# A change to a kernel

A Trainium2 kernel in Tile. Each change is traced through the code before it is run; then its result is given, and at the end why.

## The inputs

From the reference program:

~~~python
D_MODEL = 1024
BATCH = 1
SEQ = 256
DEPTH = 2
CHUNK = 64
D_MIX = D_MODEL
POOL_WINDOWS = (2, 4, 8, 16)
N_POOL_GROUPS = len(POOL_WINDOWS)
D_POOL = D_MIX // 4
POOL_GC = D_POOL // N_POOL_GROUPS
D_SGU = D_MIX // 2
SGU_HEADS = 4
SGU_HD = D_SGU // SGU_HEADS
SGU_BLOCK = 128
D_CONV = D_MIX - D_POOL - D_SGU
CONV_W = 3
D_IN = D_POOL + 2 * D_SGU + 3 * D_CONV
SPLITS = (D_POOL, D_POOL + D_SGU, D_POOL + 2 * D_SGU, D_POOL + 2 * D_SGU + D_CONV, D_POOL + 2 * D_SGU + 2 * D_CONV)
D_FF = (7 * D_MODEL) // 2
N_EXPERTS = 8
TOP_K = 2
N_DENSE = (DEPTH + 1) // 2
N_MOE = DEPTH // 2
EPS = 1e-6
Q_BLOCK = 128
D_MIX_2 = D_MODEL
N_HEADS = 8
QK_NOPE = 64
QK_ROPE = 32
QK_DIM = QK_NOPE + QK_ROPE
V_DIM = 64
Q_LORA = 384
KV_LORA = 256
ATTN_W = N_HEADS * V_DIM
CONV_W_2 = D_MIX_2 - ATTN_W
CONV_K = 31
D_FF_2 = 2816
ROPE_THETA = 10000.0
IN_COLS = Q_LORA + KV_LORA + QK_ROPE + 2 * CONV_W_2
_drawn_inputs = setup_inputs
def setup_inputs(seed=0):
    out = dict(first_inputs(seed))
    for name, value in second_inputs(seed + 1).items():
        if name != "x":
            out[name + "_2"] = value
    return out
def setup_inputs(seed=0):
    import zlib
    import numpy as np
    out = dict(_drawn_inputs(seed))
    spreads = {}
    factors = {'sgu_ln_b': 2.846,
     'router_b': 3.614,
     'ffn1_norm_2': 4.349,
     'mix_norm_2': 4.208,
     'q_latent_norm_2': 8.0,
     'kv_latent_norm_2': 8.0,
     'q_norm_2': 8.0,
     'k_norm_2': 8.0,
     'conv_ln_g_2': 4.111,
     'conv_ln_b_2': 4.411,
     'ffn2_norm_2': 5.109}
    for name, (base, spread) in spreads.items():
        noise = np.random.default_rng([zlib.crc32(name.encode()), seed]).standard_normal(out[name].shape)
        drawn = base * np.exp(spread * noise) if base else spread * noise
        out[name] = __import__('jax').numpy.asarray(drawn.astype(out[name].dtype))
    for name, factor in factors.items():
        out[name] = (out[name] * factor).astype(out[name].dtype)
    return out
~~~

## The kernel

This version passes the check below. Parts that the changes do not touch are left out, as marked.

~~~python
from collections import deque
from contextlib import ExitStack, nullcontext
import numpy as np
import concourse.bass as bass
import concourse.tile as tile
from concourse import mybir
from concourse._compat import with_exitstack
F32 = mybir.dt.float32
F32R = mybir.dt.float32r
BF16 = mybir.dt.bfloat16
AF = mybir.ActivationFunctionType
ALU = mybir.AluOpType
AX = mybir.AxisListType
PSUM = bass.MemoryType.PSUM
D = 1024
EPS = 1e-6
T = 256
NE = 8
F1 = 3584
F2 = 2816
HEADS = 8
QK = 96
TAPS = 31
SPLIT = 26
UNIT = 2048
RAW = 4
SLOTS = 96
GROUPS = SLOTS // 32
HL = 3
MORE = 2
LAG = 1
STAGES = ("mix0", "ffn0", "mix1", "moe", "f1_0", "mla0", "f2_0", "f1_1", "mla1", "f2_1")
def blocks_of(f):
    return [(f0, min(512, f - f0)) for f0 in range(0, f, 512)]
def moe_order():
    return [(e, b) for e in range(NE) for b in range(F1 // 512)]
# ... lines 37 to 57 left out
    before = np.broadcast_to(np.tril(np.ones((NE, NE), np.float32), -1).reshape(1, -1), (128, 64))
# ... lines 59 to 64 left out
    def add(key, ws, r0, rn, c0, cn, woven=1):
        ws = ws if isinstance(ws, list) else [ws]
        k = rn // 128 if woven > 1 else len(ws) * rn // 128
        plan.append((key, here[0], here[1], k, cn * len(ws) if woven > 1 else cn, [(*w, r0, rn, c0, cn) for w in ws], woven))
        here[1] += 1
    def cols(key, w, c0, cn, rows, cut):
        for i, r0 in enumerate(range(0, rows, cut)):
            add((key, i), w, r0, min(cut, rows - r0), c0, cn)
    def plan_ffn(key, gate, up, down, f):
        bl = blocks_of(f)
        def dn(b):
            for i in range(bl[b][1] // 256):
                add(((key, "d", b), i), down, bl[b][0] + i * 256, 256, 0, D)
        for b, (f0, w) in enumerate(bl):
            cols((key, "gu", b), [gate, up], f0, w, D, 128 * 1024 // w)
            if b:
                dn(b - 1)
        dn(len(bl) - 1)
    def plan_moe():
        seq = moe_order()
        def dn(e, b):
            for i in range(2):
                add(((("moe", e), "d", b), i), ("moe_w_down", (0, e)), b * 512 + i * 256, 256, 0, D)
        for i, (e, b) in enumerate(seq):
            for j in range(4):
                add(((("moe", e), "gu", b), j), [("moe_w_gate", (0, e)), ("moe_w_up", (0, e))], j * 256, 256, b * 512, 512, 4)
            if i >= LAG:
                dn(*seq[i - LAG])
        for s in seq[-LAG:]:
            dn(*s)
    def plan_mix(l):
        w = ("w_in", (l,))
        cols(("v", l), w, 768, 512, D, 512)
        cols(("a", l), w, 0, 256, D, D)
        cols(("gx", l), w, 1536, 512, D, 512)
        cols(("gb", l), w, 1280, 256, D, D)
        cols(("u", l), w, 256, 512, D, 512)
        for i, r in enumerate((0, 768, 256, 512)):
            add((("wo", l), i), ("w_out", (l,)), r, 256, 0, D)
    def plan_mla(l):
        w = ("w_in_2", (l,))
        cols(("ca", l), w, 672, 512, D, 512)
        cols(("cg", l), w, 1184, 512, D, 512)
        cols(("cq", l), w, 0, 384, D, 512)
        cols(("ck", l), w, 384, 288, D, 512)
        for i in range(2):
            add((("uq", l), i), ("w_uq_2", (l,)), 0, 384, 384 * i, 384)
        add((("ukv", l), 0), ("w_ukv_2", (l,)), 0, 256, 0, D)
        for i in range(4):
            add((("wo2", l), i), ("w_out_2", (l,)), 256 * i, 256, 0, D)
# ... lines 115 to 143 left out
class Stream:
    def __init__(self, tc, raw, hl, plan, arrays):
        self.last = None
        self.arrays = arrays
        self.tc, self.nc, self.raw, self.hl, self.plan = tc, tc.nc, raw, hl, plan
        self.loaded = self.cut = self.taken = 0
        self.tiles, self.parts = {}, {}
        self.free = deque((self.whole, len(plan)) for _ in range(RAW))
    def whole(self, pool=None, tag="raw", bufs=RAW):
        t = (pool or self.raw).tile([128, UNIT], F32, tag=tag, name="raw", bufs=bufs)
        return [t]
    def source(self, i):
        _, stage, u, k, n, *_ = self.plan[i]
        return self.arrays[f"w_{stage}"][u * 128:(u + 1) * 128, :k * n]
    def after(self):
        last = self.last
        here = last is not None and any(i is last for i in self.nc.cur_bb.bb.instructions)
        return self.tc.issue_after(last) if here else nullcontext()
# ... lines 162 to 177 left out
    def extend(self, places):
        self.free.extend(places)
        self.load()
    def ahead(self, upto):
        while self.cut < min(upto + 1, len(self.plan)) and self.plan[self.cut][1] != "moe":
# ... lines 183 to 186 left out
            h = self.hl.tile([128, UNIT], F32R, tag="wh", name="wh")
            l = self.hl.tile([128, UNIT], F32R, tag="wl", name="wl")
# ... lines 189 to 198 left out
    def hold(self, key):
        i = self.taken
        assert self.plan[i][0] == key and i == self.cut, (self.plan[i][0], key)
        self.load(i + 1)
        ts, place = self.tiles.pop(i)
        w = UNIT // len(ts)
        self.cut += 1
        self.taken += 1
        def cols(k, c, n):
            at = k * D + c
            return ts[at // w][:, at % w:at % w + n]
        return cols, place
    def give(self, units):
        for _, place in units:
            self.free.append(place)
        self.load()
    def take(self, key, more=2):
        i = self.taken
        assert self.plan[i][0] == key, (self.plan[i][0], key)
        self.ahead(i + more)
        self.taken += 1
        return self.parts.pop(i)
@with_exitstack
def model(ctx, tc, A, out, stages=STAGES):
    nc = tc.nc
    X_IN = A["x"]
    const = ctx.enter_context(tc.tile_pool(name="const", bufs=1))
    raw = ctx.enter_context(tc.tile_pool(name="raw", bufs=RAW))
    hlp = ctx.enter_context(tc.tile_pool(name="hl", bufs=HL))
    xp = ctx.enter_context(tc.tile_pool(name="xt", bufs=4))
    sm = ctx.enter_context(tc.tile_pool(name="small", bufs=6))
    tp = ctx.enter_context(tc.tile_pool(name="tmp", bufs=2))
    mm = ctx.enter_context(tc.tile_pool(name="mm", bufs=4, space=PSUM))
    acc = ctx.enter_context(tc.tile_pool(name="acc", bufs=4, space=PSUM))
    plan, ends = weight_plan(stages)
    moe_end = ends.get("moe")
    W = Stream(tc, raw, hlp, plan, A)
    X = [const.tile([128, D], F32, name=f"X{t}") for t in range(2)]
    c0 = const.tile([128, 512], F32, name="c0")
    nc.sync.dma_start(X[0], X_IN[0, 0:128, :])
    ident, tri, iota = (c0[:, i * 128:(i + 1) * 128] for i in range(3))
    before = c0[:, 384:448]
    cossin = c0[:, 448:512].rearrange("p (t c) -> p t c", t=2)
    mhalf = const.tile([128, 8], F32, name="mhalf")
    nc.gpsimd.memset(mhalf, -0.5)
    nc.scalar.activation(sm.tile([128, 8], F32, tag="s8", name="s8", bufs=8), mhalf, AF.Square)
    gcol = {"both": (const.tile([128, 16], F32, name="both"), 0, 8)}
    def load_rows(names, pool, tag, e, bufs=1):
        n = sum(k for _, k in names)
        p = pool.tile([128, 512], F32, tag=tag, name="rows", bufs=bufs)[:, :128]
        g = const.tile([128, n], F32, name="g_" + names[0][0])
# ... lines 250 to 255 left out
        def turn():
            ps = mm.tile([128, 512], F32, tag="mm", name="ps")
            nc.tensor.transpose(ps[:, :n], p[:n], ident[:n, :n])
            nc.vector.tensor_copy(g, ps[:, :n])
# ... lines 260 to 266 left out
    def gain(nm, l):
        g, r, n = gcol[nm]
        return g[:, r + l * n:r + (l + 1) * n]
    qkg = const.tile([QK, 4], F32, name="qkg")
    cw = const.tile([128, 2, 4, TAPS], F32, name="cw")
    def parameters(pool):
# ... lines 273 to 278 left out
        p = pool.tile([128, 512], F32, tag="rows2", name="rows")[:, :128]
        e.dma_start(p[0:2, :QK], A["q_norm_2"])
        e.dma_start(p[2:4, :QK], A["k_norm_2"])
        c = pool.tile([128, 512], F32, tag="rows3", name="taps")[:2 * TAPS]
        e.dma_start(c, A["conv_w_2"].rearrange("l k c -> (l k) c"))
        def turn():
# ... lines 285 to 288 left out
            ps = mm.tile([128, 512], F32, tag="mm", name="ps")
# ... lines 290 to 292 left out
            ps = mm.tile([128, 512], F32, tag="mm", name="ps")
# ... lines 294 to 297 left out
    if stages[0] != "mix0":
        with tc.tile_pool(name="rows", bufs=1) as pool:
            parameters(pool)()
    def bank(tag="mm"):
        p = mm if tag == "mm" else acc
        return p.tile([128, 512], F32, tag=tag, name=tag)
    def small(w=1):
        return sm.tile([128, w], F32, tag=f"s{w}", name=f"s{w}", bufs={1: 12, 8: 8}.get(w, 4))
    def rstd_of(ms, w=1):
        r = small(w)
        nc.gpsimd.tensor_scalar(r, ms, EPS, None, ALU.add)
        nc.gpsimd.tensor_tensor(r, r, mhalf[:, :w], op=ALU.pow)
        return r
    def mean_square(src, w, scale=None):
        ms = small()
        junk = tp.tile([128, D], F32, tag="junk", name="junk", bufs=1)
        nc.scalar.activation(junk[:, :w], src, AF.Square, scale=float(w) ** -0.5 if scale is None else scale, accum_out=ms)
        return ms
    def mul(outs, sh, sl, ks, part, first, last):
        h, l = part
        n = len(ks)
        for i, k in enumerate(ks):
            for o, (a, b), *r in outs:
                j = i + (r[0] if r else 0)
                nc.tensor.matmul(o, sh[:, k, :], h[:, j, a:b], start=first and i == 0, stop=False)
                nc.tensor.matmul(o, sh[:, k, :], l[:, j, a:b], start=False, stop=False)
            for o, (a, b), *r in outs:
                nc.tensor.matmul(o, sl[:, k, :], h[:, i + (r[0] if r else 0), a:b], start=False, stop=last and i == n - 1)
    def turn4(srcs, tag="mm"):
        ps = bank(tag)
        for j, s in enumerate(srcs):
            nc.tensor.transpose(ps[:, j * 128:(j + 1) * 128], s, ident)
        return ps[:, :len(srcs) * 128].rearrange("p (c t) -> p c t", t=128)
    def cut2(oh, ol, ps, g=None):
        n = ps.shape[1]
        src = ps
        if g is not None:
            src = tp.tile([128, 4, 128], F32, tag="t32", name="t32")[:, :n]
            nc.vector.tensor_tensor(src, ps, g.unsqueeze(2).to_broadcast([128, n, 128]), op=ALU.mult)
        nc.scalar.activation(oh, src, AF.Copy)
        nc.vector.tensor_tensor(ol, src, oh.bitcast(F32), op=ALU.subtract)
    def xt():
        x = xp.tile([128, 2, 8, 128], F32R, tag="x", name="xhl")
        return [x[:, 0], x[:, 1]]
    def quarters(dt, shape=(4, 128)):
        a = tp.tile([128, 2, 2, *shape], dt, tag="ghl", name="ghl")
        return [[a[:, i, t] for t in range(2)] for i in range(2)]
    class Norm:
        def __init__(self, g, post=None):
            self.g, self.post = g, post
            self.h, self.l, self.r = {}, {}, {}
        def turn(self, t):
            self.h[t], self.l[t] = xt()
            for j in range(2):
                ps = turn4([X[t][:, (4 * j + i) * 128:(4 * j + i + 1) * 128] for i in range(4)])
                cut2(self.h[t][:, 4 * j:4 * j + 4], self.l[t][:, 4 * j:4 * j + 4], ps, self.g()[:, 4 * j:4 * j + 4])
            r = rstd_of(mean_square(X[t], D))
            if self.post is not None:
                nc.vector.scalar_tensor_tensor(X[t], X[t], r, self.post, ALU.mult, ALU.mult)
                q = rstd_of(mean_square(X[t], D))
                nc.gpsimd.tensor_tensor(r, r, q, op=ALU.mult)
            self.r[t] = r
    class Last:
        def __init__(self, post=None):
            self.post = post
        def turn(self, t):
            cs = [slice(j * 512, (j + 1) * 512) for j in range(2)]
            if self.post is not None:
                a, b = (mean_square(X[t][:, c], 512, D ** -0.5) for c in cs)
                r = small()
                nc.gpsimd.tensor_scalar(r, a, b, EPS, ALU.add, ALU.add)
                nc.gpsimd.tensor_tensor(r, r, mhalf[:, :1], op=ALU.pow)
            for c, e in zip(cs, (nc.sync, nc.scalar)):
                if self.post is not None:
                    nc.vector.scalar_tensor_tensor(X[t][:, c], X[t][:, c], r, self.post[:, c], ALU.mult, ALU.mult)
                e.dma_start(out[0, t * 128:(t + 1) * 128, c], X[t][:, c])
    def residual(t, y, f=None):
        for j in range(2):
            xs = X[t][:, j * 512:(j + 1) * 512]
            if f is None:
                nc.vector.tensor_tensor(xs, y[t][j], xs, op=ALU.add)
            else:
                nc.vector.scalar_tensor_tensor(xs, y[t][j], f, xs, ALU.mult, ALU.add)
    def halves(y, t):
        return [(y[t][j], (j * 512, (j + 1) * 512)) for j in range(2)]
    def finish(keys, y, sh, sl, ks, nout, f=None, first=False):
        u = W.take(keys[0], 1)
        v = W.take(keys[1], 0)
        mul(halves(y, 0), sh[0], sl[0], ks[0], u, first, False)
        mul(halves(y, 0), sh[0], sl[0], ks[1], v, False, True)
        residual(0, y, f)
        mul(halves(y, 1), sh[1], sl[1], ks[0], u, first, False)
        nout.turn(0)
        W.ahead(W.taken + 1)
        for o in [[o] for o in halves(y, 1)] if isinstance(nout, Last) else [halves(y, 1)]:
            mul(o, sh[1], sl[1], ks[1], v, False, True)
        residual(1, y, f)
    def begin(keys, nin, n):
        ps = [bank(), bank()]
        u = W.take(keys[0], 1)
        v = W.take(keys[1], 0)
        for t in range(2):
            mul([(ps[t][:, :n], (0, n))], nin.h[t], nin.l[t], range(4), u, True, False)
            if t == 0:
                nin.turn(1)
                W.ahead(W.taken)
                mul([(ps[0][:, :n], (0, n))], nin.h[0], nin.l[0], range(4, 8), v, False, True)
        mul([(ps[1][:, :n], (0, n))], nin.h[1], nin.l[1], range(4, 8), v, False, True)
        return ps
    def project(key, parts, nin, n, kmap, tag="mm"):
        ps = [bank(tag), bank(tag)]
        for i in range(parts):
            u = W.take((key, i))
            for t in range(2):
                mul([(ps[t][:, :n], (0, n))], nin.h[t], nin.l[t], kmap[i], u, i == 0, i == parts - 1)
        return ps
    K2 = [range(0, 4), range(4, 8)]
    K1 = [range(0, 8)]
    def ffn(key, f, nin, nout, half=None):
        bl = blocks_of(f)
        nb = len(bl)
        y, gh, gl, g32 = [], {}, {}, {}
        def gate_up(b, between=lambda: None):
# ... lines 421 to 423 left out
            def part(t, i, u):
                if t not in ps:
                    ps[t] = [bank(), bank()]
                mul([(p[:, :w], (0, w), j * n) for j, p in enumerate(ps[t])], nin.h[t], nin.l[t], range(i * n, (i + 1) * n), u, i == 0, (i + 1) * n == 8)
# ... lines 428 to 444 left out
            g32[b] = [tp.tile([128, 512], F32, tag="g32", name="g32", bufs=4) for _ in range(2)]
# ... lines 446 to 449 left out
        def turn_g(b, tag="mm"):
            w = bl[b][1] // 128
            g = g32.pop(b)
            gh[b], gl[b] = quarters(F32R)
            for t in range(2):
                ps = turn4([g[t][:, i * 128:(i + 1) * 128] for i in range(w)], tag)
                cut2(gh[b][t][:, :w], gl[b][t][:, :w], ps)
        def down(b, i):
            if not y:
                y.extend([bank("acc") for _ in range(2)] for _ in range(2))
            u = W.take(((key, "d", b), i))
            for t in range(2):
                mul(halves(y, t), gh[b][t], gl[b][t], range(2 * i, 2 * i + 2), u, b == 0 and i == 0, False)
        for b in range(nb):
            gate_up(b, (lambda: turn_g(0, "acc")) if b == 1 else lambda: None)
            if b:
                down(b - 1, 0)
                turn_g(b)
                if b < nb - 1:
                    down(b - 1, 1)
        if bl[-1][1] == 512:
            down(nb - 2, 1)
            finish([((key, "d", nb - 1), i) for i in range(2)], y, gh[nb - 1], gl[nb - 1], [range(0, 2), range(2, 4)], nout, half)
        else:
            cat = [[Two(a[b1][t], a[b2][t]) for t in range(2)] for a in (gh, gl) for b1, b2 in [(nb - 2, nb - 1)]]
            finish([((key, "d", nb - 2), 1), ((key, "d", nb - 1), 0)], y, cat[0], cat[1], [range(2, 4), range(4, 6)], nout, half)
    class Two:
        def __init__(self, a, b):
            self.a, self.b = a, b
        def __getitem__(self, i):
            p, k, c = i
            return self.a[p, k, c] if k < 4 else self.b[p, k - 4, c]
    def mixer1_const(l, pool):
        c = {}
        c["c1"] = pool.tile([128, 2048], F32, name="c1")
        nc.sync.dma_start(c["c1"], A["cst1"])
        for nm, key, w in (("lg", "sgu_ln_g", 512), ("lb", "sgu_ln_b", 512), ("ps", "pool_scale", 256)):
            c[nm] = pool.tile([128, w], F32, name=nm)
            nc.sync.dma_start(c[nm], A[key][l][None, :].to_broadcast([128, w]))
        c["cw"] = pool.tile([128, 3, 256], F32, name="cw1")
        for k in range(3):
            nc.sync.dma_start(c["cw"][:, k], A["conv_w"][l, k][None, :].to_broadcast([128, 256]))
        c["pw"] = pool.tile([128, 2, 128], F32, name="pw")
# ... lines 493 to 496 left out
        c["bs"] = pool.tile([4, 128], F32, name="bs")
        nc.sync.dma_start(c["bs"], A["sgu_b"][l])
        c["ws"] = pool.tile([128, 4, 128], F32, name="ws")
        nc.sync.dma_start(c["ws"], A["sgu_w"][l].rearrange("h i j -> i h j"))
        return c
    def mixer1(l, nin, nout, c, pool):
# ... lines 503 to 505 left out
        def group(t, src, w, k0):
            r = rstd_of(mean_square(src, w))
            n = w // 128
            s = tp.tile([128, 512], F32, tag="gn", name="gn")
            nc.vector.tensor_scalar(s[:, :w], src, r, None, ALU.mult)
            return lambda: cut2(yh[t][:, k0:k0 + n], yl[t][:, k0:k0 + n],
                                turn4([s[:, i * 128:(i + 1) * 128] for i in range(n)]), gain("group_g", l)[:, k0:k0 + n])
        ps_v = begin([(("v", l), i) for i in range(2)], nin, 512)
        vn = []
        for t in range(2):
            v = tp.tile([128, 512], F32, tag="g32", name="vn", bufs=4)
# ... lines 517 to 543 left out
        wsT = pool.tile([128, 4, 128], F32, name="wsT")
# ... lines 545 to 547 left out
        bsT = pool.tile([128, 4], F32, name="bsT")
# ... lines 549 to 588 left out
        for t in range(2):
# ... lines 590 to 592 left out
            m = tp.tile([128, 512], F32, tag="g32", name="mixed", bufs=4)
# ... lines 594 to 618 left out
    def mla_const(l, pool):
        c = {}
        c["rg"] = pool.tile([128, 2, 32], F32, name="rg")
        for i, nm in enumerate(("q_norm_2", "k_norm_2")):
            nc.sync.dma_start(c["rg"][:, i], A[nm][l, 64:96][None, :].to_broadcast([128, 32]))
        c["neg"] = pool.tile([1, 64], BF16, name="neg")
        nc.gpsimd.memset(c["neg"], -1e30)
        c["low"] = pool.tile([1, 128], BF16, name="low")
        nc.gpsimd.memset(c["low"][:, 0:64], 1.0)
        nc.gpsimd.memset(c["low"][:, 64:128], 0.0)
        c["rot"] = pool.tile([128, 2, 2, 4, 16], F32, name="rot")
# ... lines 630 to 635 left out
        c["uT"] = pool.tile([128, 4, T + TAPS - 1], F32, name="uT")
        nc.gpsimd.memset(c["uT"][:, :, 0:TAPS - 1], 0.0)
        return c
    def rope(dst, src, rot, n):
        a, b = src[:, :, 0:16], src[:, :, 16:32]
        w = [rot[:, j].unsqueeze(1).to_broadcast([128, n, 16]) for j in range(4)]
        t1, t2, t3 = (tp.tile([128, 8, 16], F32, tag=f"rp{i}", name=f"rp{i}", bufs=1)[:, :n] for i in range(3))
        e = nc.gpsimd
        e.tensor_tensor(t1, a, w[0], op=ALU.mult)
        e.tensor_tensor(t2, b, w[1], op=ALU.mult)
        e.tensor_tensor(t3, a, w[2], op=ALU.mult)
        e.tensor_tensor(dst[:, :, 0:16], t1, t2, op=ALU.subtract)
        e.tensor_tensor(t1, b, w[3], op=ALU.mult)
        e.tensor_tensor(dst[:, :, 16:32], t3, t1, op=ALU.add)
    def mla(l, nin, nout, c, pool):
# ... lines 651 to 654 left out
        for t in range(2):
            b = tp.tile([128, 512], F32, tag="g32", name="ug", bufs=4)
# ... lines 657 to 659 left out
        cv = [pool.tile([128, T], F32, name=f"cv{i}") for i in range(4)]
        def tap(i, k):
            src = uT[:, i, k:k + T]
            w = cw[:, l, i, k:k + 1]
            if k == 0:
                nc.vector.tensor_scalar(cv[i], src, w, gain("conv_b_2", l)[:, i:i + 1], ALU.mult, ALU.add)
            else:
                nc.vector.scalar_tensor_tensor(cv[i], src, w, cv[i], ALU.mult, ALU.add)
        def pe_conv(i, k0):
            ps = bank("acc")
            for k in range(k0, TAPS):
                d = pool.tile([128, 128], F32, tag="diag", name="diag", bufs=4)
                nc.scalar.activation(d, ident, AF.Copy, scale=cw[:, l, i, k:k + 1])
                nc.tensor.matmul(ps[:, :T], d, uT[:, i, k:k + T], start=k == k0, stop=k == TAPS - 1)
            if k0:
                nc.vector.tensor_tensor(cv[i], ps[:, :T], cv[i], op=ALU.add)
            else:
                nc.scalar.activation(cv[i], ps[:, :T], AF.Identity, bias=gain("conv_b_2", l)[:, i:i + 1])
# ... lines 678 to 694 left out
        for t in range(2):
            s = tp.tile([128, 512], F32, tag="g32", name="cq", bufs=4)[:, :384]
# ... lines 697 to 703 left out
        for t in range(2):
            s = pool.tile([128, 288], F32, name=f"ck{t}")
# ... lines 706 to 708 left out
        for t in range(2):
            s = lat["k", t][0][:, 256:288]
            rp = tp.tile([128, 1, 32], F32, tag="rpk", name="rpk")
# ... lines 712 to 719 left out
        q_sb = [pool.tile([128, HEADS, QK], F32, tag="qk", name="q", bufs=2) for t in range(2)]
        kv = [pool.tile([128, HEADS, 128], F32, name=f"kv{t}") for t in range(2)]
# ... lines 722 to 736 left out
        for t in range(2):
            sq = tp.tile([128, D], F32, tag="junk", name="junk", bufs=1)[:, :768].rearrange("p (h d) -> p h d", h=8)
# ... lines 739 to 745 left out
        qT = [pool.tile([QK, 4, T], F32, name=f"qT{j}") for j in range(2)]
        kT = [pool.tile([QK, 4, T], F32, name=f"kT{j}") for j in range(2)]
        def heads_T(dst, src, g, t):
            for j in range(2):
                ps = bank()
                for h in range(4):
                    nc.tensor.transpose(ps[:QK, h * 128:(h + 1) * 128], src[:, 4 * j + h, :], ident)
                nc.scalar.activation(dst[j][:, :, t * 128:(t + 1) * 128], ps[:QK].rearrange("p (h t) -> p h t", h=4),
                                     AF.Copy, scale=qkg[:, 2 * g + l:2 * g + l + 1])
        for t in range(2):
            heads_T(qT, q_sb[t], 0, t)
            sk = tp.tile([128, D], F32, tag="junk", name="junk", bufs=1)[:, :512].rearrange("p (h d) -> p h d", h=8)
# ... lines 758 to 763 left out
            k = pool.tile([128, HEADS, QK], F32, tag="qk", name="k", bufs=2)
# ... lines 765 to 769 left out
        for t in range(2):
# ... lines 771 to 774 left out
            for h0 in range(0, HEADS, per):
# ... lines 776 to 785 left out
                p = tp.tile([128, 512], F32, tag="gn", name="gn")
# ... lines 787 to 791 left out
                pT = tp.tile([128, 4, 128], F32, tag="t32", name="t32")
# ... lines 793 to 799 left out
            b = tp.tile([128, 512], F32, tag="g32", name="at", bufs=4)
# ... lines 801 to 810 left out
        with tc.high_priority(offset=100):
            css = quarters(F32)[0]
            for t in range(2):
# ... lines 814 to 820 left out
                b = tp.tile([128, 512], F32, tag="g32", name="cn", bufs=4)
                nc.vector.tensor_scalar(b, ps, ag[:, 0:1], r, ALU.subtract, ALU.mult)
                ps = turn4([b[:, i * 128:(i + 1) * 128] for i in range(4)])
                s = css[t]
                for i in range(4):
                    nc.scalar.activation(s[:, i], ps[:, i], AF.Silu, scale=gain("conv_ln_g_2", l)[:, i:i + 1], bias=gain("conv_ln_b_2", l)[:, i:i + 1])
                cut2(ch[t][:, 4:8], cl[t][:, 4:8], s)
        finish([(("wo2", l), 2), (("wo2", l), 3)], y, ch, cl, [range(4, 6), range(6, 8)], nout)
    class Route:
        def __init__(self, pool, early):
            self.pool = pool
            self.gb = early.tile([128, D], F32, name="gb2")
            nc.sync.dma_start(self.gb, A["norm2_g"][1][None, :].to_broadcast([128, D]))
            self.rw = early.tile([128, 8, NE], F32, name="rw")
            nc.sync.dma_start(self.rw, A["router_w"][0].rearrange("(c p) e -> p c e", p=128))
            nc.vector.tensor_tensor(self.rw, self.rw, gain("norm2_g", 1).unsqueeze(2).to_broadcast([128, 8, NE]), op=ALU.mult)
            self.rb = early.tile([128, NE], F32, name="rb")
            nc.sync.dma_start(self.rb, A["router_b"][0][None, :].to_broadcast([128, NE]))
            self.ones = early.tile([128, 128], F32, name="ones")
            nc.gpsimd.memset(self.ones, 1.0)
            self.h, self.l = [], []
            self.lg, self.sel, self.one, self.pos, self.comb = (pool.tile([128, 2, NE], F32, name=n) for n in ("lg", "sel", "one", "pos", "comb"))
        def turn(self, t):
            hT = []
            for j in range(2):
                ps = turn4([X[t][:, (4 * j + i) * 128:(4 * j + i + 1) * 128] for i in range(4)])
                s = tp.tile([128, 4, 128], F32, tag="t32", name="t32")
                nc.scalar.activation(s, ps, AF.Copy)
                hT.append(s)
            r = rstd_of(mean_square(X[t], D))
            ps = bank()
            for k in range(8):
                nc.tensor.matmul(ps[:, :NE], hT[k // 4][:, k % 4, :], self.rw[:, k, :], start=k == 0, stop=k == 7)
            nc.vector.scalar_tensor_tensor(self.lg[:, t], ps[:, :NE], r, self.rb, ALU.mult, ALU.add)
            sel = self.choose() if t else None
            hn = tp.tile([128, D], F32, tag="junk", name="junk", bufs=1)
            h, l = xt()
            hf, lf = (a.rearrange("p c t -> p (c t)") for a in (h, l))
            nc.vector.scalar_tensor_tensor(hn, X[t], r, self.gb, ALU.mult, ALU.mult)
            nc.scalar.activation(hf, hn, AF.Copy)
            with tc.issue_after(sel.ins) if t else nullcontext():
                nc.vector.tensor_tensor(lf, hn, hf.bitcast(F32), op=ALU.subtract)
            self.h.append(hf)
            self.l.append(lf)
        def choose(self):
            n = [128, 2, NE, NE]
            mine, other = self.lg.unsqueeze(3).to_broadcast(n), self.lg.unsqueeze(2).to_broadcast(n)
            gt, eq = (tp.tile([128, 2, 64], F32, tag=f"rp{i}", name=f"rp{i}", bufs=1).rearrange("p t (e j) -> p t e j", e=NE) for i in range(2))
            nc.vector.tensor_tensor(eq, other, mine, op=ALU.is_equal)
            nc.vector.tensor_tensor(gt, other, mine, op=ALU.is_gt)
            nc.vector.tensor_tensor(eq, eq, before.rearrange("p (e j) -> p e j", e=NE).unsqueeze(1).to_broadcast(n), op=ALU.mult)
            nc.vector.tensor_tensor(gt, gt, eq, op=ALU.add)
            rank = tp.tile([128, 16], F32, tag="rp2", name="rp2", bufs=1)
            nc.vector.tensor_reduce(rank, gt, AX.X, ALU.add)
            rank = rank.rearrange("p (t e) -> p t e", t=2)
            sel = nc.vector.tensor_scalar(self.sel, rank, 1.5, None, ALU.is_lt)
            ps = bank()
            nc.tensor.matmul(ps[:, :NE], tri, self.sel[:, 0], start=True, stop=True)
            nc.tensor.matmul(ps[:, NE:2 * NE], tri, self.sel[:, 1], start=True, stop=False)
            nc.tensor.matmul(ps[:, NE:2 * NE], self.ones, self.sel[:, 0], start=False, stop=True)
            nc.vector.tensor_copy(self.pos, ps[:, :2 * NE].rearrange("p (t e) -> p t e", t=2))
            nc.vector.tensor_scalar(self.one, rank, 0.5, None, ALU.is_lt)
            return sel
        def gates(self):
            for t in range(2):
                top, ex, sm_, g1, g2, nm, s2 = small(8), small(), small(), small(), small(), small(), small(8)
                nc.vector.max(top, self.lg[:, t])
                nc.vector.tensor_scalar(nm, top[:, 0:1], -1.0, None, ALU.mult)
                nc.scalar.activation(ex, top[:, 1:2], AF.Exp, bias=nm)
                nc.vector.tensor_scalar(sm_, ex, 1.0, None, ALU.add)
                nc.vector.reciprocal(g1, sm_)
                nc.vector.tensor_tensor(g2, ex, g1, op=ALU.mult)
                nc.vector.tensor_tensor(s2, self.sel[:, t], self.one[:, t], op=ALU.subtract)
                nc.vector.tensor_scalar(s2, s2, g2, None, ALU.mult)
                nc.vector.scalar_tensor_tensor(self.comb[:, t], self.one[:, t], g1, s2, ALU.mult, ALU.add)
        def fullest(self):
            ps = bank()
            for i in range(2):
                nc.tensor.matmul(ps[:, :NE], self.ones, self.sel[:, i], start=i == 0, stop=i == 1)
            self.counts = self.pool.tile([1, NE + 1], mybir.dt.int32, name="counts")
            nc.vector.tensor_copy(self.counts[:, :NE], ps[0:1, :NE])
            most = small()
            nc.vector.tensor_reduce(most, ps[:, :NE], AX.X, ALU.max)
            nc.vector.tensor_copy(self.counts[:, NE:], most[0:1])
    def moe(R, nout, pool):
        nb = F1 // 512
        seq = moe_order()
        xe, S, y, yf, gT, prod, held = {}, {}, {}, {}, {}, {}, {}
        todo = deque()
        first, end = moe_end - 6 * len(seq), moe_end
        def lent(p, n):
            return lambda: [p.tile([128, UNIT], F32, tag=n, name="raw")]
        W.extend([(lent(hlp, n), end - 6) for n in ("wh", "wl") * HL] + [(lent(xp, "x"), end - 16), (lent(xp, "x"), first + 30 * LAG)]
                 + [(lent(tp, "ghl"), end)] * 2)
        def gather(p):
            S[p] = pool.tile([128, 2, 2, SLOTS], F32R, tag="S", name="S", bufs=2)
            for t in range(2):
                for e in range(2):
                    nc.vector.tensor_scalar(S[p][:, t, e], iota[:, :SLOTS], R.pos[:, t, 2 * p + e:2 * p + e + 1],
                                            R.sel[:, t, 2 * p + e:2 * p + e + 1], ALU.is_equal, ALU.mult)
            xe[p] = pool.tile([128, 8, 2, SLOTS], F32, tag="xe", name="xe", bufs=2)
            w = 2 * SLOTS
            for j in range(4):
                ps = bank()
                for i in range(2):
                    k = 2 * j + i
                    o = ps[:, i * w:(i + 1) * w]
                    for t in range(2):
                        s = S[p][:, t].rearrange("p e s -> p (e s)")
                        nc.tensor.matmul(o, R.h[t][:, k * 128:(k + 1) * 128], s, start=t == 0, stop=False)
                        nc.tensor.matmul(o, R.l[t][:, k * 128:(k + 1) * 128], s, start=False, stop=t == 1)
                v = ps[:, :2 * w].rearrange("p (k e s) -> p k e s", k=2, e=2)
                if j % 2:
                    nc.vector.tensor_copy(xe[p][:, 2 * j:2 * j + 2], v)
                else:
                    nc.scalar.activation(xe[p][:, 2 * j:2 * j + 2], v, AF.Copy)
        def strips(gs):
            return [(g, c) for g in gs for c in range(4 // len(gs))]
        def gate_up(i, gs):
            e, b = seq[i]
            if ("gu", i) not in held:
                held["gu", i] = [W.hold(((("moe", e), "gu", b), j)) for j in range(4)]
            units = held["gu", i]
            n = 256 * len(gs)
            ps = bank()
            for k in range(8):
                for j, (g, c) in enumerate(strips(gs)):
                    nc.tensor.matmul(ps[32 * j:32 * j + 32, :n], xe[e // 2][:, k, e % 2, 32 * g:32 * g + 32],
                                     units[k // 2][0](k % 2, c * n, n), start=k == 0, stop=k == 7)
            s = prod[i, gs] = tp.tile([128, 512], F32, tag="g32", name="gs", bufs=4)[:, :n // 2].rearrange("p (q c) -> p q c", c=128)
            v = ps[:, :n].rearrange("p (q s c) -> p q s c", s=2, c=128)
            nc.scalar.activation(s, v[:, :, 0], AF.Silu)
            nc.vector.tensor_tensor(s, v[:, :, 1], s, op=ALU.mult)
        def turn_g(i, gs):
            s, n = prod.pop((i, gs)), len(gs)
            ps = bank()
            for q in range(n):
                nc.tensor.transpose(ps[:, q * 128:(q + 1) * 128], s[:, q], ident)
            a = gT[i, gs] = pool.tile([128, n, 128], F32, tag=f"gT{gs[0]}", name="gT", bufs=LAG + 1)
            nc.scalar.activation(a, ps[:, :n * 128].rearrange("p (q c) -> p q c", q=n), AF.Copy)
        def down(i, gs):
            e, b = seq[i]
            if ("d", i) not in held:
                held["d", i] = [W.hold(((("moe", e), "d", b), j)) for j in range(2)]
            units = held["d", i]
            n, w = len(gs), 256 * len(gs)
            if b == 0:
                y[e, gs] = bank("acc")
            a, o = gT.pop((i, gs)), y[e, gs]
            for k in range(4):
                for j, (g, c) in enumerate(strips(gs)):
                    at = (k // n + (g - gs[0]) * 2) * 32
                    last = nc.tensor.matmul(o[32 * j:32 * j + 32, :w], a[:, k % n, at:at + 32], units[k // 2][0](k % 2, c * w, w),
                                            start=b == 0 and k == 0, stop=b == nb - 1 and k == 3)
            if b == nb - 1:
                if e not in yf:
                    yf[e] = pool.tile([SLOTS, D], F32, tag="yf", name="yf", bufs=1)
                    nc.gpsimd.memset(yf[e][64:SLOTS], 0.0)
                for j, (g, c) in enumerate(strips(gs)):
                    r, v = yf[e][32 * g:32 * g + 32, c * w:(c + 1) * w], o[32 * j:32 * j + 32, :w]
                    if j % 2:
                        nc.vector.tensor_copy(r, v)
                    else:
                        nc.scalar.activation(r, v, AF.Copy)
            return last.ins
        def back(e):
            yh, yl = (a.rearrange("p c t -> p (c t)")[:SLOTS] for a in xt())
            nc.scalar.activation(yh, yf[e], AF.Copy)
            nc.vector.tensor_tensor(yl, yf[e], yh.bitcast(F32), op=ALU.subtract)
            ST = pool.tile([SLOTS, 2, 128], F32R, tag="ST", name="ST", bufs=1)
            ps = bank()
            for t in range(2):
                nc.tensor.transpose(ps[:SLOTS, t * 128:(t + 1) * 128], S[e // 2][:, t, e % 2, :].bitcast(F32), ident)
            nc.scalar.activation(ST, ps[:SLOTS, :256].rearrange("p (t s) -> p t s", t=2), AF.Copy)
            def scatter(ts=range(2)):
                for t in ts:
                    for q in range(2):
                        ps = bank()
                        for n, a in enumerate((yh, yl)):
                            nc.tensor.matmul(ps, ST[:, t, :], a[:, q * 512:(q + 1) * 512], start=n == 0, stop=n == 1)
                        xs = X[t][:, q * 512:(q + 1) * 512]
                        nc.vector.scalar_tensor_tensor(xs, ps, R.comb[:, t, e:e + 1], xs, ALU.mult, ALU.add)
            todo.append(scatter)
        main, rest = (0, 1), (2,)
        n = len(seq)
        gather(0)
        loads, counts = nc.values_load_multi_w_load_instructions(R.counts[0:1, :NE + 1], min_val=0, max_val=T,
                                                             skip_runtime_bounds_check_because="the values are only compared")
        for i in range(n + LAG):
            j = i - LAG
            now, late = [], []
            if i < n:
                e, b = seq[i]
                with nullcontext() if i else tc.issue_after(next(x.ins for x in loads if x.ins.engine == mybir.EngineType.PE)):
                    gate_up(i, main)
                now.append(lambda: gate_up(i, rest))
            if i == 2:
                R.gates()
            if i == n - 2:
                nout.post = post_of(A["final_g"])
            while todo:
                todo.popleft()()
            if i == 2 * nb + 1:
                with tc.If(counts[NE] > SLOTS):
                    for base in range(SLOTS, T, 128):
                        second(R, base)
            behind = nullcontext()
            if j >= 0:
                behind = tc.issue_after(down(j, main))
                (now if i < n and seq[j][0] == e else late).append(lambda: down(j, rest))
            if i < n:
                now.append(lambda: turn_g(i, rest))
            for at, fs in ((j, late), (i, now)):
                if fs:
                    with tc.If(counts[seq[at][0]] > 64):
                        for f in fs:
                            f()
            if i < n:
                with behind:
                    turn_g(i, main)
            W.give(held.pop(("gu", i), []) + held.pop(("d", j), []))
            if j >= 0 and seq[j][1] == nb - 1:
                back(seq[j][0])
            if i < n and e % 2 == 1 and b == nb - 3 and e < NE - 1:
                gather(e // 2 + 1)
        last = todo.popleft()
        last((0,))
        nout.turn(0)
        last((1,))
        W.ahead(W.taken)
    def second(R, base):
        def copy(tag, src, shape=(4, 128)):
            o = tp.tile([128, *shape], F32, tag=tag, name="o2")
            nc.scalar.activation(o, src, AF.Copy)
            return o
        at = {u[0]: i for i, u in enumerate(plan)}
        def rows(key, c0):
            t = tp.tile([128, D], F32, tag="junk", name="w2", bufs=1).rearrange("p (k n) -> p k n", k=2)
            nc.sync.dma_start(t, W.source(at[key]).rearrange("p (k n) -> p k n", n=D)[:, :, c0:c0 + 512])
            return t
        def woven(key, i):
            t = tp.tile([128, D], F32, tag="junk", name="w2", bufs=1)
            for k in range(2):
                nc.sync.dma_start(t[:, k * 512:(k + 1) * 512].rearrange("p (j n) -> p j n", j=4),
                                  W.source(at[key])[:, k * D:(k + 1) * D].rearrange("p (j s n) -> p j s n", j=4, s=2)[:, :, i])
            return t.rearrange("p (k n) -> p k n", k=2)
        for e in range(NE):
            S2 = [tp.tile([128, 128], F32, tag="rp0", name="S2", bufs=1), tp.tile([128, 128], F32, tag="rp1", name="S2", bufs=1)]
            for t in range(2):
                nc.vector.tensor_scalar(S2[t], iota, float(base), R.pos[:, t, e:e + 1], ALU.add, ALU.is_equal)
                nc.vector.tensor_scalar(S2[t], S2[t], R.sel[:, t, e:e + 1], None, ALU.mult)
            x2 = [None, None]
            for j in range(2):
                ps = bank()
                for i in range(4):
                    k = 4 * j + i
                    for n, (t, a) in enumerate([(t, a) for t in range(2) for a in (R.h, R.l)]):
                        nc.tensor.matmul(ps[:, i * 128:(i + 1) * 128], a[t][:, k * 128:(k + 1) * 128].bitcast(F32), S2[t], start=n == 0, stop=n == 3)
                x2[j] = copy("t32", ps.rearrange("p (c t) -> p c t", c=4))
            y = [bank("acc"), bank("acc")]
            for b in range(F1 // 512):
                pg, pu = bank(), bank()
                for i, ps in enumerate((pg, pu)):
                    for k in range(8):
                        if k % 2 == 0:
                            r = woven(((("moe", e), "gu", b), k // 2), i)
                        nc.tensor.matmul(ps, x2[k // 4][:, k % 4, :], r[:, k % 2], start=k == 0, stop=k == 7)
                g = tp.tile([128, 512], F32, tag="gn", name="g2")
                nc.scalar.activation(g, pg, AF.Silu)
                nc.vector.tensor_tensor(g, pu, g, op=ALU.mult)
                gT = copy("gn", turn4([g[:, k * 128:(k + 1) * 128] for k in range(4)]))
                for k in range(0, 4, 2):
                    for q in range(2):
                        r = rows(((("moe", e), "d", b), k // 2), q * 512)
                        for j in range(2):
                            nc.tensor.matmul(y[q], gT[:, k + j, :], r[:, j], start=b == 0 and k + j == 0, stop=b == F1 // 512 - 1 and k + j == 3)
            ps = bank()
            for t in range(2):
                nc.tensor.transpose(ps[:, t * 128:(t + 1) * 128], S2[t], ident)
            ST = copy("gn", ps[:, :256].rearrange("p (t s) -> p t s", t=2), (2, 128))
            for q in range(2):
                ys = copy("gn", y[q], (512,))
                for t in range(2):
                    ps = bank()
                    nc.tensor.matmul(ps, ST[:, t, :], ys, start=True, stop=True)
                    xs = X[t][:, q * 512:(q + 1) * 512]
                    nc.vector.scalar_tensor_tensor(xs, ps, R.comb[:, t, e:e + 1], xs, ALU.mult, ALU.add)
    def norm_for(s, post, i=0):
        if s is None:
            return Last(post)
        nm, l = {"mix": ("norm1_g", s[3:]), "ffn": ("norm2_g", "0"), "f1_": ("ffn1_norm_2", s[3:]), "f2_": ("ffn2_norm_2", s[3:]),
                 "mla": ("mix_norm_2", s[3:])}[s[:3]]
        return Norm(lambda: gain("both" if nm == "ffn1_norm_2" and i else nm, int(l)), post)
    def post_of(ap):
        t = xp.tile([128, D], F32, tag="x", name="post")
        nc.sync.dma_start(t, ap[None, :].to_broadcast([128, D]))
        return t
    nin = None
    route = ExitStack()
    for i, s in enumerate(stages):
        nxt = stages[i + 1] if i + 1 < len(stages) else None
        if nxt == "moe" or s == "moe" and nin is None:
            rpool = route.enter_context(tc.tile_pool(name="route", bufs=1))
            W.extend([(lambda: W.whole(rpool, "rawx", MORE), moe_end)] * MORE)
        with ExitStack() as st:
            pool = st.enter_context(tc.tile_pool(name=f"st{i}", bufs=1))
            if nin is None:
                nin = Route(rpool, pool) if s == "moe" else norm_for(s, None)
                nin.turn(0)
                if s == "moe":
                    nin.turn(1)
                    nin.fullest()
            post = None
            if s.startswith("f2_"):
                post = post_of(A["post_norm_2"][int(s[3])])
            if nxt == "moe":
                nout = Route(rpool, pool)
            else:
                nout = norm_for(nxt, post, 1)
            if s.startswith("mix"):
                mixer1(int(s[3]), nin, nout, mixer1_const(int(s[3]), pool), pool)
                if nxt == "moe":
                    nout.turn(1)
                    nout.fullest()
            elif s == "ffn0":
                ffn("ffn0", F1, nin, nout)
            elif s == "moe":
                moe(nin, nout, pool)
            elif s.startswith("mla"):
                mla(int(s[3]), nin, nout, mla_const(int(s[3]), pool), pool)
            else:
                ffn(s, F2, nin, nout, 0.5)
            nin = nout
        if s == "moe":
            route.close()
    nin.turn(1)
_INS = [
    "x", "norm1_g", "w_in", "pool_w", "pool_scale", "sgu_ln_g", "sgu_ln_b", "sgu_w", "sgu_b", "conv_w", "group_g",
    "w_out", "norm2_g", "ffn_w_gate", "ffn_w_up", "ffn_w_down", "router_w", "router_b", "moe_w_gate", "moe_w_up",
    "moe_w_down", "final_g", "ffn1_norm_2", "ffn1_w_gate_2", "ffn1_w_up_2", "ffn1_w_down_2", "mix_norm_2", "w_in_2",
    "q_latent_norm_2", "w_uq_2", "kv_latent_norm_2", "w_ukv_2", "q_norm_2", "k_norm_2", "conv_w_2", "conv_b_2",
    "conv_ln_g_2", "conv_ln_b_2", "w_out_2", "ffn2_norm_2", "ffn2_w_gate_2", "ffn2_w_up_2", "ffn2_w_down_2", "post_norm_2",
]
def kernel(**inputs):
    import concourse.bacc as bacc
    from concourse.bass_utils import run_bass_kernel_spmd
    nc = bacc.Bacc("TRN2", target_bir_lowering=False, num_devices=1)
    given = {n: np.ascontiguousarray(np.asarray(inputs[n])) for n in _INS}
    given.update(constants())
    plan, _ = weight_plan(STAGES)
    streamed = {w[0] for u in plan for w in u[5]}
    given = {**{n: a for n, a in given.items() if n not in streamed}, **laid_out(plan, given)}
    args = {n: nc.dram_tensor(f"in_{n}_dram", a.shape, mybir.dt.from_np(a.dtype), kind="ExternalInput").ap() for n, a in given.items()}
    out = nc.dram_tensor("out_0_dram", (1, T, D), F32, kind="ExternalOutput").ap()
    with tile.TileContext(nc) as tc:
        model(tc, args, out)
    r = run_bass_kernel_spmd(nc, [{f"in_{n}_dram": a for n, a in given.items()}], core_ids=[0])
    return r.results[0]["out_0_dram"]
~~~

## The check

Each version is built for the chip and then run in the instruction-level simulator with its race detector on. The run must end, and the outputs must be finite and agree with the reference within bounds. A version can fail by a data race, a semaphore race, a deadlock, NaN or inf, wrong values, a read of memory that it has not written, or a refusal by the build. The simulator fills memory that was never written with NaN and refuses most reads of bytes that still belong to an earlier tile. Tile gives a tile its slot at its first write; tiles of one tag take their slots in the order in which the code first writes them, while other ready work may be reordered; a deadlock over slots is found when the kernel is built. The race detector takes semaphore waits and drains, with what follows from them, as order. Queue order serves between TensorE's matmuls and transposes, except in the row-tile case below; on another engine it does not order a compute instruction's write after an earlier compute instruction's read, whatever the distance. It also counts as data races, when nothing orders them, two engines on one PSUM bank and 32-partition quadrant, reads included; two matmuls from different row tiles of one tiling mode into one bank and quadrant; and two Pool instructions in which different Q7 cores both read or both write the same 16 partitions, the cores being counted from each operand's start partition. A wait on an engine's compute instruction covers its earlier compute instructions. Most reads of SBUF or PSUM bytes last written under another tensor's name are refused, padding included.

## Change 1, to the kernel above

~~~diff
--- before.py
+++ after.py
@@ -1020,7 +1020,7 @@
                 nout.post = post_of(A["final_g"])
             while todo:
                 todo.popleft()()
-            if i == 2 * nb + 1:
+            if i == 5 * nb + 1:
                 with tc.If(counts[NE] > SLOTS):
                     for base in range(SLOTS, T, 128):
                         second(R, base)
~~~

### Trace

1. The diff has one hunk. In `moe`, the guard of the block that calls `second(R, base)` changes from `i == 2 * nb + 1` to `i == 5 * nb + 1`. It touches the position of the `tc.If(counts[NE] > SLOTS)` block, hence tags "junk", "t32", "gn", "rp0", "rp1", PSUM tags "mm" and "acc", the reads of `R.h`, `R.l`, `R.pos`, `R.sel`, `R.comb`, and the adds into `X`. No shape or index changes.

2. Position. `nb = F1 // 512` = 7, so the block moves from i = 15 to i = 36. `seq` has 56 entries and the loop runs i = 0..56, so i = 36 occurs exactly once. seq[15] is (2, 1) and seq[36] is (5, 1): the same phase, block 1 of an expert. `range(96, 256, 128)` still gives bases 96 and 224.

3. Are `R.h` and `R.l` still alive at i = 36? They lie in xp tiles of tag "x" (four slots). Their other readers are the `gather` matmuls. `gather(e // 2 + 1)` is called for odd e < 7 at b = 4: i = 11, 25 and 39. The last, `gather(3)`, comes at i = 39, after the moved block. The release therefore lies past i = 39 in both versions, and the slots cannot pass to another tile before `second` reads them.

4. Can another "x" tile be blocked by this? At i = 36 the tag holds two Route tiles, the place lent until `end - 16`, and the tile of `back(4)`. The other lent place ended at `first + 30 * LAG`, which is 30 units or five iterations in. `second` takes no "x" tile, and the Route tiles live no longer than before. `post_of` at i = 54 is untouched. No new slot demand arises.

5. PSUM "acc": does `second` find two free banks with `y = [bank("acc"), bank("acc")]`? At i = 35, j = 34 is (4, 6): `down(34, main)` copies its result into `yf[4]`, and `down(34, rest)` goes to `late`, since expert 4 is not e = 5, and is executed there at `for at, fs in ((j, late), (i, now))`. At i = 36 the block stands before `down(35, main)`, which is the first to run `y[e, gs] = bank("acc")` for expert 5. So no `y` is open across the block, just as at i = 15 with expert 2.

6. PSUM "mm": `gate_up(36, main)` ends with the Silu and the multiply that read its bank; the scatter banks are consumed by their `scalar_tensor_tensor`. `turn_g(36, main)` follows later. Within `second`, `pg, pu` plus the turn bank need at most three of four. No bank is held open across the If.

7. SBUF tags: "t32" has two slots for `x2[0]`, `x2[1]`; "gn" serves g with gT, then ST with each ys; "junk" and "rp0/1" have one slot per use, with S2[0] and S2[1] under different tags. Is anything else in those tags live at i = 36? The moe loop itself uses "g32", "gT…", "xe", "S", "yf", "ST" and "x". "ghl" is lent to the stream but `second` does not take it. `nout.turn(0)`, which uses "junk" and "t32", comes after the loop. These tags are free.

8. Data: `R.gates()` at i = 2 wrote `R.comb`; `pos` and `sel` were written in `choose` before moe. All precede 36. `W.source` reads DRAM weight arrays for any plan index, whether or not the stream has consumed that unit, and nothing printed writes them.

9. Does the order of additions matter? `scatter` for expert 4 was queued by `back(4)` at i = 35 and pops in `while todo` before the block. Each adds into `X` in place. Does any reader see `X` between 15 and 36? Only scatter reads and updates it; `nout.turn(0)` comes after the loop. Gather reads `R.h`, not `X`. Only fp32 rounding order changes, far below a routing or value change.

10. Registers: `counts[NE]` now lives until i = 36. All nine values are live at the start anyway, and `counts[7]` must survive to the final iterations, so the peak does not rise.

11. Stream: at i = 36 the held "gu" units belong to iteration 36, plus none of "d" yet. `second` asks for no raw slot, so it cannot wait on a `W.give`. The lines of `load` are left out; `after` checks that `last` is in the current basic block.

12. Weighing: no fault was found. The riskiest new access is `second` reading `R.h`/`R.l` at i = 36, closed by `gather(e // 2 + 1)` still reading them at i = 39. The forecast is that this version passes.

Verdict before the run: it passes the check (chance of passing: 95 in 100).

### Result

The version passed the check. It also gave the right result on a Trainium2 chip.

## Why change 1 passed

A near version deadlocked:

~~~text
DeadlockException: Deadlock detected!
Tile yf_18663 (needed by I-18664, InstMemset from kernel.py::978) is waiting for a slot of tag 'yf' (without tag= or offset=, a tile's tag is its name) of pool 'st3' (bufs=1); all of that tag's slots are held by yf_17744.
Tile acc_8534 (needed by I-8489, BassTileConditionalBlock from kernel.py::1024) is waiting for a slot of tag 'acc' (without tag= or offset=, a tile's tag is its name) of pool 'acc' (bufs=4); only 2 of that tag's slots are held (by acc_8235, acc_8289), but this control-flow block can't start until as many are free as its body uses.
[cut]
~~~

From that version to this one:

~~~diff
--- before.py
+++ after.py
@@ -1021,5 +1021,5 @@
             while todo:
                 todo.popleft()()
-            if i == 5 * nb + 3:
+            if i == 5 * nb + 1:
                 with tc.If(counts[NE] > SLOTS):
                     for base in range(SLOTS, T, 128):
~~~

The tight spot is PSUM tag "acc", `bufs=4`. At i = 35, j = 34 is (4, 6), so expert 4's accumulators are copied into `yf[4]`, the `rest` strip in the `late` If. At i = 36 the moved block precedes `down(35, main)`, and seq[35] = (5, 0) is what first reaches `if b == 0: y[e, gs] = bank("acc")` for expert 5. All four slots can therefore be free.

The near version guards on `i == 5 * nb + 3`, i = 38. By then `down(35, ...)` at i = 36 has opened expert 5's `y` for `main` and `rest`. They accumulate until b = 6, which is drained at i = 42, after the block. The message shows two slots held, by acc_8235 and acc_8289 (likely these two). Two were free, yet the block could not start.

The deciding rule is in the message: a control-flow block "can't start until as many are free as its body uses". That body, which takes two "acc" banks per expert, must count for more than two. The `yf` line is likely a consequence: yf_17744 is likely expert 5's, waiting for accumulators stuck behind the block. The original i = 15 had the same phase, before expert 2's `y`.

The trace in hindsight. The forecast was right. Step 5 decided it: no `y` is open at i = 36, and its recount holds.

Its question was too weak, though: "does `second` find two free banks". The near version had two of four free and still deadlocked, so the block needs more than two. Only the conclusion that no `y` is open saves the step.

Step 12 called `R.h`/`R.l` the riskiest access. The near version's i = 38 also precedes `gather(3)` at i = 39, so that line does not separate the two versions; the "acc" phase does.

Step 11 rested partly on `load`, which is left out. The pass settles the doubts about slots and registers for this build. Whether the run took the `counts[NE] > SLOTS` branch is not shown.

To carry over. When a Tile `If` block is moved inside a loop, count the slots of each tag still held at the new place, such as by open accumulators, and do not set against the free ones just one trip's need of the block's body.
